# Two-layer encoder with pooling, grouped attention, gated merge and convolutional MLP

A Trainium2 kernel in Tile, and a series of changes to it. Each change is traced through the code, then its result is given.

For each of two layers the kernel forms values, a windowed pooling branch, three groups of attention heads, a gated merge of the two branches, an output projection and a gated MLP, with residual sums kept in `h`. The class `Weights` loads raw weight tiles, splits each piece into a high and a low float32r part in five rotating slots or, where `use` names a slot, in a tag of `big`, and hands the pieces out in order, so that PE builds each product from three passes. The SBUF pool `big` has one slot per tag, so a tag such as "gates", "k0" or "q0" passes from one tile to the next only when the earlier tile's last access is done; the PSUM pools `acc` and `mmp` have four slots each. Through the projection and attention part `manual_schedule` keeps PE, ACT and DVE in source order, and `step`, called once per weight piece by each `by_tokens` that is given it, places the attention functions listed in `steps` between the matmuls.

## The inputs

The reference program's inputs, by name, type and shape:

~~~text
x: float32 [1, 256, 1024]
w_in: float32 [2, 1024, 7680]
w_pool: float32 [2, 4, 256, 256]
pool_scale: float32 [2, 1024]
w_a: float32 [2, 1024, 1024]
w_b: float32 [2, 512, 1024]
w_o: float32 [2, 1024, 1024]
norm1: float32 [2, 1024]
norm2: float32 [2, 1024]
w_up: float32 [2, 1024, 5632]
conv_w: float32 [2, 3, 2816]
conv_b: float32 [2, 2816]
w_down: float32 [2, 2816, 1024]
rel_bias: float32 [32, 12]
norm_f: float32 [1024]
~~~

## The kernel

This version passes the check below. Parts that the changes do not touch are left out, as marked.

~~~python
from contextlib import ExitStack
import numpy as np
import concourse.bass as bass
import concourse.tile as tile
from concourse import mybir
from concourse._compat import with_exitstack
from concourse.masks import make_identity
F32 = mybir.dt.float32
F32R = mybir.dt.float32r
AF = mybir.ActivationFunctionType
ALU = mybir.AluOpType
AX = mybir.AxisListType
PE, ACT, DVE = mybir.EngineType.PE, mybir.EngineType.Activation, mybir.EngineType.DVE
P = 128
D = 1024
S = 256
DEPTH = 2
KD = D // P
HD = 128
HPG = 4
NG = 3
NH = HPG * NG
AW = NH * HD
DFF = 2816
NF = DFF // P
EPS = 1e-6
NEG = -(2.0**100)
WINDOWS = (2, 4, 8, 16)
PAD = 8
C_Q, C_K, C_V, C_GP, C_GA = 1024, 1024 + AW, 1024 + 2 * AW, 1024 + 3 * AW, 2048 + 3 * AW
NT = 5
WARM = ((P,) * 6, (P // 2,), (P, P // 2))
BLOCKS = ((0, 1), (2, 4), (3, 5))
NQ = NF // 4
LAG = 6
HALF_GROUPS = {4: (3, 0), 8: (3, 1), 12: (4, 0), 14: (4, 1)}
HALVES = (slice(0, 512), slice(512, D))
SEGMENTS = (HALVES, (slice(0, 512), slice(512, 768), slice(768, D)))
def _buckets(rel):
    n = -rel
    ret = (n < 0).astype(np.int32) * 16
    n = np.abs(n)
    large = 8 + (np.log(np.maximum(n, 1) / 8) / np.log(1024 / 8) * 8).astype(np.int32)
    large = np.minimum(large, 15)
    return (ret + np.where(n < 8, n, large)).astype(np.int32)
# ... lines 46 to 58 left out
def _runs(n):
    t = _bias_table()[:32].reshape(32, NT, 256)[:, n]
    runs = []
    for b in range(32):
        places = np.nonzero(t[b])[0]
        if len(places):
            step = int(places[1] - places[0]) if len(places) > 1 else 1
            assert (np.diff(places) == step).all()
            runs.append((b, int(places[0]), len(places), step))
    return runs
def _edge_table():
    rows = []
    for w in WINDOWS:
        h = w // 2
        left = [w / (i + h) for i in range(h)]
        right = [w / (S - i + h) for i in range(S - h + 1, S)]
        rows.append(left + right + [1.0] * (16 - w + 1))
    return np.asarray(rows, np.float32).reshape(1, 64)
class Weights:
    RAW, BUFS, LOOK = 3, 5, 3
    def __init__(self, tc, pool, idle):
        self.tc, self.nc, self.pool, self.idle = tc, tc.nc, pool, idle
        self.loads, self.pieces = [], []
        self.n_loaded, self.n_split, self.n_got = 0, 0, 0
        self.look = self.LOOK
        self.raw, self.split = {}, {}
        self.live = set()
        self.behind, self.later = (), []
        self.last = [None, None]
        self.loads_behind = {}
        self.n_scaled, self.gains = 0, None
    def add(self, src, shape, cuts, tag=None):
        n = len(self.loads)
        self.loads.append((src, shape, tag))
        return [(n, cut, c_shape) for cut, c_shape in cuts]
    def use(self, pieces, slots=()):
        slots = list(slots) + [None] * len(pieces)
        self.pieces += [p + (slot,) for p, slot in zip(pieces, slots)]
    def load(self, upto):
        while self.n_loaded < min(upto, len(self.loads)):
            if self.n_loaded not in self.raw:
                self.load_one(self.n_loaded)
            self.n_loaded += 1
    def load_one(self, n):
        src, shape, tag = self.loads[n]
        if tag is None:
            t = self.pool.tile([P, *shape], F32, tag="raw", bufs=self.RAW, name=f"raw{n}")
        else:
            t = self.idle.tile([P, *shape], F32, tag=tag, name=f"raw{n}")
        held = self.loads_behind.get(n)
        with self.tc.issue_after(held.ins) if held else ExitStack():
            for columns, some in src if isinstance(src, list) else ((slice(None), src),):
                self.last_load = self.nc.sync.dma_start(out=t[:, :, columns], in_=some)
        self.raw[n] = t
    def load_by(self, n):
        src, shape, tag = self.loads[self.n_loaded]
        t = self.pool.tile([P, *shape], F32, tag="raw", bufs=self.RAW, name=f"raw{self.n_loaded}")
        self.raw[self.n_loaded] = t
        self.n_loaded += 1
        step = shape[0] // n
        for c in range(0, shape[0], step):
            self.nc.sync.dma_start(out=t[:, c : c + step], in_=src[:, c : c + step])
            yield
    def queue_behind(self, insts, n, first=0):
        first = max(first, self.n_split)
        self.later = self.later[-3:] + [(insts, range(first, first + n))]
        self.behind = insts
# ... lines 126 to 144 left out
    def open_next(self):
        nc, i = self.nc, self.n_split
        n, cut, shape, slot = self.pieces[i]
        if slot is None:
            self.live.add(i)
            h, l = (
                self.pool.tile([P, *shape], F32R, tag=tag, bufs=self.BUFS, name=f"{tag}{i}")
                for tag in ("wh", "wl")
            )
        else:
            tag, part, of = (*slot, 0, 1)[:3]
            if part == 0:
                self.shared = self.idle.tile([P, of, 2, *shape], F32R, tag=tag, name=f"{tag}{i}")
# ... lines 158 to 161 left out
        if i >= self.n_scaled:
            def make(n):
                if n == 0:
                    inst = nc.scalar.copy(out=h, in_=src)
                else:
                    inst = nc.vector.tensor_sub(out=l, in0=src, in1=h.bitcast(F32))
                self.last[n] = inst
                return inst
            return [(lambda: make(0), lambda: make(1))]
        def scaled(j):
            k = (i * shape[0] + j) % KD
            g = self.gains[:, k : k + 1]
            return (
                lambda: nc.scalar.activation(h[:, j], src[:, j], AF.Copy, scale=g),
                lambda: nc.vector.scalar_tensor_tensor(
                    out=l[:, j], in0=src[:, j], scalar=g, in1=h[:, j].bitcast(F32),
                    op0=ALU.mult, op1=ALU.subtract,
                ),
                lambda: nc.vector.tensor_scalar_mul(h[:, j], src[:, j], g),
            )
        return [scaled(j) for j in range(shape[0])]
    def get(self):
        i = self.n_got
        self.n_got += 1
        self._split(i + 1 + self.look)
        return i, self.split[i]
    def after_splits(self):
        queued = ExitStack()
        for inst in self.last:
            queued.enter_context(self.tc.issue_after(inst.ins))
        return queued
    def free(self, i):
        self.live.discard(i)
@with_exitstack
def encoder(ctx, tc, x, w_in, w_pool, pool_scale, w_a, w_b, w_o, norm1, norm2, w_up, conv_w,
            conv_b, w_down, rel_bias, norm_f, onehot, edges, out):
    nc = tc.nc
    const = ctx.enter_context(tc.tile_pool(name="const", bufs=1))
    wpool = ctx.enter_context(tc.tile_pool(name="weights", bufs=1))
    big = ctx.enter_context(tc.tile_pool(name="big", bufs=1))
    sm = ctx.enter_context(tc.tile_pool(name="small", bufs=2))
    acc = ctx.enter_context(tc.tile_pool(name="acc", bufs=4, space=bass.MemoryType.PSUM))
    mmp = ctx.enter_context(tc.tile_pool(name="mmp", bufs=4, space=bass.MemoryType.PSUM))
    dram = ctx.enter_context(tc.tile_pool(name="dram", bufs=1, space=bass.MemoryType.DRAM))
    W = Weights(tc, wpool, big)
    def cols(w, c0):
        src = w[:, c0 : c0 + 256].rearrange("(k p) c -> p k c", p=P)
        return W.add(
            src, (8, 256), [((lambda t, j=j: t[:, :, j * P : (j + 1) * P]), (8, P)) for j in (0, 1)]
        )
    def rows(w, r0, n=2, c0=0, width=1024, tag=None, pieces=2):
        src = w[r0 : r0 + n * P, c0 : c0 + width].rearrange("(k p) c -> p k c", p=P)
        h = n // pieces
        return W.add(
            src, (n, width), [((lambda t, j=j: t[:, j * h : (j + 1) * h, :]), (h, width)) for j in range(pieces)],
            tag,
        )
    def pairs_of_heads(l, r0, base, pairs):
# ... lines 220 to 230 left out
        )
    first_up = []
    for l in range(DEPTH):
        for g in range(NG):
# ... lines 235 to 260 left out
        for c in range(4):
            W.use(rows(w_o[l], c * 256))
        first_up.append((len(W.pieces), len(W.loads)))
        slots = (("v1",), ("ybig",), ("at2",))
        for j in range(2):
# ... lines 266 to 283 left out
    h = const.tile([P, 2, D], F32, name="h")
    xv = x[0].rearrange("(m t) d -> m t d", t=2)
    def gain(src):
        g = sm.tile([P, D], F32, tag="gain", bufs=1, name="gain")
        nc.sync.dma_start(out=g, in_=src.partition_broadcast(P))
        return g
    ident = const.tile([P, P], F32, name="ident")
    mhalf = const.tile([P, 1], F32, name="mhalf")
    gcol = const.tile([P, KD], F32, name="gcol")
    def begin():
        rows8 = sm.tile([KD, P], F32, tag="gain", bufs=1, name="grows")
        nc.scalar.dma_start(out=rows8, in_=norm1[0].rearrange("(k p) -> k p", p=P))
        first, second = W.load_by(4), W.load_by(2)
        def part_of_x(t, n):
            nc.sync.dma_start(out=h[:, t, HALVES[n]], in_=xv[:, t, HALVES[n]])
# ... lines 299 to 311 left out
        ps = mmp.tile([P, P], F32, tag="mm", name="gain_ps")
# ... lines 313 to 315 left out
        ps = mmp.tile([P, P], F32, tag="mm", name="warm_ps")
        warm(ps, ones, WARM[1])
        return lambda widths: warm(ps, ones, widths)
    def warm(ps, a, widths):
        for n in widths:
            nc.tensor.matmul(ps[:, 0:n], a, a[:, 0:n], start=True, stop=True)
    prm = const.tile([P, DEPTH, 96], F32, name="prm")
    hps = const.tile([P, DEPTH, 8], F32, name="hps")
    edge = const.tile([P, 4, 16], F32, name="edge")
    def load_params():
        nc.sync.dma_start(out=edge.rearrange("p a b -> p (a b)"), in_=edges[0].partition_broadcast(P))
        for l in range(DEPTH):
            rowst = sm.tile([96, P], F32, tag="s", name="prow")
            nc.sync.dma_start(out=rowst[0:66, :], in_=conv_w[l].rearrange("w (f p) -> (w f) p", p=P))
            nc.sync.dma_start(out=rowst[66:88, :], in_=conv_b[l].rearrange("(f p) -> f p", p=P))
            nc.sync.dma_start(out=rowst[88:96, :], in_=pool_scale[l].rearrange("(f p) -> f p", p=P))
            pt = mmp.tile([P, 512], F32, tag="mm", name="prm_ps")
            nc.tensor.transpose(pt[:, :96], rowst, ident[:96, :96])
            nc.vector.tensor_copy(prm[:, l, :], pt[:, :96])
            nc.vector.tensor_scalar_mul(hps[:, l, :], prm[:, l, 88:96], 0.5)
    bt = const.tile([P, HPG, NT * P], F32, name="bt")
    def build_bias():
        rbt = sm.tile([HPG, NG, 32], F32, tag="rb", bufs=1, name="rbt")
        fsb = big.tile([HPG, NT, 256], F32, tag="m2", name="fsb")
# ... lines 340 to 347 left out
        for n, g in ((0, 0), (1, 0), (3, 1), (4, 2)):
            for b, j, count, step in _runs(n):
                nc.gpsimd.tensor_copy(
                    fsb[:, n, j : j + (count - 1) * step + 1 : step],
                    rbt[:, g, b : b + 1].to_broadcast([HPG, count]),
                )
# ... lines 354 to 356 left out
        fd = dram.tile([1, HPG * NT * 256], F32, name="fd")
# ... lines 358 to 362 left out
    def bias_of(t, hh):
        b = bt[:, hh]
        (pstep, pn), _ = b.ap
        blocks, first = (-2 * P, 4 * P - 1) if t == 0 else (-3 * P, 5 * P - 1)
        return bass.AP(b.tensor, b.offset + first, [[pstep, pn], [blocks, 2], [-1, 256]])
    class Norm:
        def __init__(self, fin, ahead=None):
            self.fin, self.ahead = fin, ahead
            self.xn = big.tile([P, 2, D], F32, tag="xn", name="xn")
            self.ss = [sm.tile([P, 4], F32, tag="ss", name="ss") for _ in range(2)]
        def add(self, t, n, cc, ps=None):
            ss = self.ss[t]
            if ps is not None:
                nc.vector.tensor_add(out=h[:, t, cc], in0=ps, in1=h[:, t, cc])
            junk = sm.tile([P, 512], F32, tag="s", name="junk")
# ... lines 378 to 380 left out
            )
            if self.ahead is not None:
                nc.vector.tensor_mul(out=self.xn[:, t, cc], in0=h[:, t, cc], in1=self.ahead[:, cc])
            if n == 0:
# ... lines 385 to 387 left out
            if cc.stop == D:
                r = sm.tile([P, 1], F32, tag="rstd", name="rstd")
# ... lines 390 to 392 left out
    def to_channels(x2, psum, g):
        tag = "acc" if psum is acc else "mm"
        def fin(t, r, xn):
            for n in range(4):
                cc = slice(n * 256, (n + 1) * 256)
                nc.vector.scalar_tensor_tensor(
                    out=xn[:, cc], in0=h[:, t, cc], scalar=r[:, 0:1], in1=g[:, cc],
                    op0=ALU.mult, op1=ALU.mult,
                )
            for n in range(2):
                pt = psum.tile([P, 4, P], F32, tag=tag, name="xt_ps")
                ks = slice(4 * n, 4 * n + 4)
                for k in range(4):
                    c0 = (4 * n + k) * P
                    nc.tensor.transpose(pt[:, k, :], xn[:, c0 : c0 + P], ident)
                oh, ol = (x2[:, ks, part, t, :] for part in (0, 1))
                last = [
                    nc.scalar.copy(out=oh, in_=pt),
                    nc.vector.tensor_sub(out=ol, in0=pt, in1=oh.bitcast(F32)),
                ]
                if n == 0:
                    yield
            if t == 1:
                W.queue_behind(last, 6)
        return fin
    ov = out[0].rearrange("(m t) d -> m t d", t=2)
    def store(t, r, xn):
        nc.vector.tensor_scalar_mul(xn[:, 0:512], xn[:, 0:512], r[:, 0:1])
        nc.sync.dma_start(out=ov[:, t, 0:512], in_=xn[:, 0:512])
        nc.scalar.mul(out=xn[:, 512:], in_=xn[:, 512:], mul=r[:, 0:1])
        nc.sync.dma_start(out=ov[:, t, 512:], in_=xn[:, 512:])
        yield
    class LastNorm(Norm):
        def add(self, t, n, cc, ps):
            if not (t and cc.stop == D):
                return super().add(t, n, cc, ps)
            ss = self.ss[t]
            junk = sm.tile([P, 512], F32, tag="s", name="junk")
            nc.scalar.activation(
# ... lines 432 to 434 left out
            r = sm.tile([P, 1], F32, tag="rstd", name="rstd")
# ... lines 436 to 438 left out
        def finish(self, t, r, xn):
            first, rest = HALVES
            nc.vector.tensor_scalar_mul(xn[:, rest], xn[:, rest], r[:, 0:1])
            nc.sync.dma_start(out=ov[:, t, rest], in_=xn[:, rest])
            nc.scalar.mul(out=xn[:, first], in_=xn[:, first], mul=r[:, 0:1])
            nc.scalar.dma_start(out=ov[:, t, first], in_=xn[:, first])
            yield
    turns = {"rest": False}
    def two_sums(x2, nk, *chunks):
        wide, rests = ([(c, k, kind) for c in chunks for k in range(nk)] for kind in (True, False))
        first = rests if turns["rest"] else wide
        last = wide if turns["rest"] else rests
        for steps in (first, last):
            for (ps, wh, wl), k, kind in steps:
                out, w, x = (ps, wh, x2[:, k]) if kind else (ps[:, 1], wl, x2[:, k, 0])
                nc.tensor.matmul(
                    out, w(k), x, start=(steps is first and k == 0),
                    stop=(steps is last and k == nk - 1), skip_group_check=turns["rest"],
                )
        turns["rest"] = not turns["rest"]
    ready = []
    def proj(x2, n=1):
        if not ready:
            pieces = [W.get() for _ in range(n)]
            ps = [mmp.tile([P, 2, S], F32, tag="mm", name="proj_ps") for _ in range(n)]
# ... lines 464 to 474 left out
    def halves(a):
        return a.rearrange("p (t m) -> p t m", t=2)
    def in_order(a):
        return a.rearrange("p (m t) -> p t m", t=2)
    def add_up(out, sums):
        nc.scalar.copy(out=out, in_=sums[1])
        nc.vector.tensor_add(out=out, in0=sums[0], in1=out)
    def row_mm(ps, ah, al, wh, wl, first, last, on):
        nc.tensor.matmul(ps, ah, wh, start=first, stop=False, skip_group_check=on)
        nc.tensor.matmul(ps, ah, wl, start=False, stop=False, skip_group_check=on)
        nc.tensor.matmul(ps, al, wh, start=False, stop=last, skip_group_check=on)
    def residual_mm(parts, n, done, hold=4, fill=None, whole=False):
        ps = [[acc.tile([P, 512], F32, tag="acc", name="res_ps") for _ in range(2)] for _ in range(2)]
        def one(part, ps_, t, cc, start, stop, on=False):
            ah, al, wh, wl = part
            row_mm(ps_, ah[:, t], al[:, t], wh[:, 0, cc], wl[:, 0, cc], start, stop, on)
        held = []
        for k in range(n):
            ah, al = parts(k)
            i, (wh, wl) = W.get()
            part = (ah, al, wh, wl)
# ... lines 496 to 503 left out
            else:
                held.append((i, part))
            yield
        if whole:
            cc = SEGMENTS[1][-1]
            rest = mmp.tile([P, D - cc.start], F32, tag="mm", name="res2_ps")
            nc.vector.tensor_add(out=rest, in0=ps[1][1][:, cc.start - 512 :], in1=h[:, 1, cc])
        then, half = None, None
        for t in range(2):
            for m, cc in enumerate(SEGMENTS[t]):
                c, c0 = divmod(cc.start, 512)
                res = ps[t][c][:, c0 : c0 + cc.stop - cc.start]
                if c0:
                    if whole:
                        res = rest
                    else:
                        nc.vector.tensor_add(out=h[:, t, cc], in0=res, in1=h[:, t, cc])
                        res = mmp.tile([P, cc.stop - cc.start], F32, tag="mm", name="res2_ps")
                for j, (i, part) in enumerate(held):
                    one(part, res, t, cc, c0 != 0 and j == 0 and not whole, j == hold - 1, whole and t * c == 1)
                if half:
                    run(half)
                    half = None
                if then and m:
                    half = then()
                    next(half)
                    then = None
                then = done(t, m, cc, res) or then
        if half:
            run(half)
        rest = fill() if fill else None
        half = then()
        next(half)
        if rest:
# ... lines 538 to 541 left out
    def run(gen):
        for _ in gen:
            pass
    def v_tile():
        return acc.tile([P, 512], F32, tag="acc", name="v_ps")
    def v_sum(ps, x2, t, n, piece, last=3):
        _, (wh, wl) = piece
        passes = [(0, wh, 0), (0, wl, 0), (1, wh, 0), (0, wh, 1), (0, wl, 1), (1, wh, 1)]
        for m, (part, w, j) in enumerate(passes):
            nc.tensor.matmul(
                ps, x2[:, 2 * n + j, part, t, :], w[:, j, :], start=(n + m == 0),
                stop=(n == last and m == 5),
            )
    def by_tokens(x2, n, at_once=1, then=None, ps=None, begin=0, end=None,
                  ahead=None):
        if ps is None:
            ps = [mmp.tile([P, 512], F32, tag="mm", name="t_ps") for _ in range(2)]
        for i0 in range(begin, n if end is None else end, at_once):
            if ahead:
                next(ahead)
            held = [W.get() for _ in range(at_once)]
            for t in range(2):
                for i, piece in enumerate(held, i0):
                    v_sum(ps[t], x2, t, i, piece, n - 1)
            for i, _ in held:
                W.free(i)
            if then:
                then()
        return ps
    def to_chunks(rows, y, z, parts):
        turned = nc.vector.transpose(out=y.rearrange("p q c j -> p c q j"), in_=rows)
        d = dram.tile([P, 4, P], F32, tag="turned", bufs=4, name="turned")
        nc.sync.dma_start(out=d, in_=y.rearrange("p q c j -> p q (c j)"))
        for q in range(4):
            there = nc.sync.dma_start(
                out=z[32 * q : 32 * q + 32].rearrange("p a c j -> p a (c j)"),
                in_=d[:, q].rearrange("(a i) x -> i a x", a=4),
            )
        hi, lo = (p.rearrange("p c (a j) -> p a c j", a=4) for p in parts)
        made = nc.scalar.copy(out=hi, in_=z), nc.vector.tensor_sub(out=lo, in0=z, in1=hi.bitcast(F32))
        return turned, there, made
    def cross(rows, y, z, name, after=None):
# ... lines 584 to 586 left out
        d = dram.tile([2 * P, 4, P], F32, tag=name, bufs=2, name=name)
# ... lines 588 to 596 left out
    def two_parts(tag, name):
        return big.tile([P, KD, 2, 2, P], F32R, tag=tag, name=name)
    def begin_values_of_x():
        more = begin()
        W.gains = gcol
        raw_x = [
            big.tile([P, KD, 2, P], F32R, tag=tag, name=name) for tag, name in (("xn", "xuh"), ("q1", "xul"))
        ]
        xuh, xul = raw_x
        ss = [sm.tile([P, 4], F32, tag="ss", name="ss") for _ in range(2)]
        rs = [sm.tile([P, 1], F32, tag="rstd", name="rstd") for _ in range(2)]
        def turn_x(ts, c0, n):
            ks = slice(c0, c0 + n)
            pt = mmp.tile([P, n, len(ts), P], F32, tag="mm", name="xt_ps")
# ... lines 611 to 616 left out
            def keep():
                nc.scalar.copy(out=xuh[:, ks, tt, :], in_=pt)
                nc.vector.tensor_sub(
                    out=xul[:, ks, tt, :], in0=pt, in1=xuh[:, ks, tt, :].bitcast(F32)
                )
            return keep
        def square(t, n):
            cc = HALVES[n]
            junk = sm.tile([P, 512], F32, tag="p", bufs=3, name="junk")
# ... lines 626 to 639 left out
        def whole(n, tag):
            ks = slice(4 * n, 4 * n + 4)
            f = big.tile([P, 4, 2, P], F32, tag=tag, name="xu")
            nc.vector.tensor_add(out=f, in0=xuh[:, ks].bitcast(F32), in1=xul[:, ks].bitcast(F32))
            return f
        ps = [v_tile() for _ in range(2)]
        chunks, pieces = {}, []
        def split(k):
            if k % 2 == 0:
                pieces.append(W.n_split)
                chunks[k], chunks[k + 1] = W.open_next()
            return chunks[k]
        def product(t, k, kind):
            wh, wl = W.split[pieces[k // 2]]
            a, w = {"hh": (xuh, wh), "lh": (xul, wh), "hl": (xuh, wl)}[kind]
            first = k == 0 and kind == "hh"
            last = k == KD - 1 and kind == ("lh" if t else "hl")
            return nc.tensor.matmul(ps[t], a[:, k, t, :], w[:, k % 2, :], start=first, stop=last)
        def both(k):
            hi, lo, _ = split(k)
            hi()
            return lo()
        def products(*steps):
            for t, k, kinds in steps:
                for kind in kinds:
                    last = product(t, k, kind)
            return last
        every = ("hh", "lh", "hl")
        keep = turn_x((0,), 0, 2)
# ... lines 669 to 699 left out
        products((1, 4, every), (0, 5, every))
        f0 = whole(0, "q0")
        both(6)
        products((1, 5, every), (0, 6, every))
        both(7)
        products((1, 6, every), (0, 7, every))
        f1 = whole(1, "k0")
        pe = products((1, KD - 1, ("hh", "hl", "lh")))
        W.load(6)
        W.n_got = W.n_split
        for _ in range(4):
            for hi, lo, *_ in W.open_next():
                act, dve = hi(), lo()
        W.queue_behind((act, dve, pool), 4)
        return rs, raw_x, (f0, f1), ps, pe
    def first_values(rs, raw_x, fs, done, pe, keep_values):
        xuh, xul = raw_x
        x2 = two_parts("x", "x2")
        rows = mmp.tile([P, 2, P], F32, tag="mm", name="r_ps")
# ... lines 719 to 721 left out
        for k in range(0, KD, 2):
# ... lines 723 to 728 left out
            oh, ol = (x2[:, k : k + 2, part] for part in (0, 1))
            nc.scalar.copy(out=oh, in_=f)
            nc.vector.tensor_sub(out=ol, in0=f, in1=oh.bitcast(F32))
        ps = done
# ... lines 733 to 749 left out
    for l in range(DEPTH):
        vh = big.tile([P, 2, 512], F32R, tag="v0", name="vh")
        vl = big.tile([P, 2, 512], F32R, tag="gates", name="vl")
        v = big.tile([P, 2, 2 * 512], F32, tag="v1", name="v")
        def keep_values(t, g, ps, r=None):
            out = v[:, t, (g - 1) * 512 : g * 512] if g else vh[:, t]
            if r is None:
                nc.scalar.copy(out=out, in_=ps)
                if g == 0:
                    nc.vector.tensor_sub(out=vl[:, t], in0=ps, in1=vh[:, t].bitcast(F32))
# ... lines 760 to 788 left out
        pl2 = [
            big.tile([P, KD // 2, 2, 2, P], F32R, tag=tag, name="pl2") for tag in ("ybig", "xn")
        ]
        pooled = {}
        for gi in range(3, -1, -1):
            w = WINDOWS[gi]
            u = sm.tile([P, 2, S + 2 * PAD], F32, tag="u", name="u")
# ... lines 796 to 804 left out
            while sh < w:
                nxt = sm.tile([P, 2, S + 2 * PAD], F32, tag="us", name="us")
# ... lines 807 to 819 left out
                nc.vector.tensor_mul(out=cur[:, :, r], in0=cur[:, :, r], in1=e)
            pd = sm.tile([P, 2, S], F32, tag="us", name="pd")
            nc.vector.scalar_tensor_tensor(
                out=pd, in0=cur[:, :, o : o + S], scalar=1.0 / w, in1=u[:, :, PAD : PAD + S],
                op0=ALU.mult, op1=ALU.subtract,
            )
            both = pl2[gi // 2][:, gi % 2 * 2 : gi % 2 * 2 + 2]
            ph, pl = both[:, :, 0], both[:, :, 1]
            pd = pd.rearrange("p k (m t) -> p k t m", t=2)
            nc.scalar.copy(out=ph, in_=pd)
            nc.vector.tensor_sub(out=pl, in0=pd, in1=ph.bitcast(F32))
            pooled[gi] = both
        def pool_out(po2):
            for j in range(2):
                i, (wh, wl) = W.get()
                for gg in range(2):
                    for oc in range(2):
                        ps = mmp.tile([P, 2, S], F32, tag="mm", name="pool_ps")
                        cc = slice(oc * P, (oc + 1) * P)
                        two_sums(
                            pooled[2 * j + gg], 2,
                            (ps, lambda k: wh[:, 2 * gg + k, cc], lambda k: wl[:, 2 * gg + k, cc]),
                        )
                        c = 4 * j + 2 * gg + oc
                        sc = hps[:, l, c : c + 1]
                        po = sm.tile([P, 2, P], F32, tag="u", name="po")
                        nc.scalar.mul(out=po, in_=halves(ps[:, 1]), mul=sc)
                        nc.vector.scalar_tensor_tensor(
                            out=po, in0=halves(ps[:, 0]), scalar=sc, in1=po, op0=ALU.mult, op1=ALU.add
                        )
                        nc.scalar.copy(out=po2[:, c, 0], in_=po)
                        nc.vector.tensor_sub(out=po2[:, c, 1], in0=po, in1=po2[:, c, 0].bitcast(F32))
                    if gg:
                        W.free(i)
                    yield
        q = big.tile([P, 2, 4, 2, P], F32, tag="q1", name="q")
        kk = big.tile([P, 2, 2 * 4, 4, 32], F32, tag="k1", name="k")
        probs, turned, ptiles = {}, {}, {}
        def scores(hh):
            pss, rest = [], []
            ql, kl = (lows[hh // 2][:, j, hh % 2] for j in range(2))
            for t in range(2):
                ps = acc.tile([P, 512], F32, tag="acc", name="s_ps")
# ... lines 863 to 867 left out
                for g in (1, 2):
# ... lines 869 to 872 left out
                    )
                pss.append(ps)
            for t in range(2):
                s = sm.tile([P, 512], F32, tag="s", name="s")
# ... lines 877 to 881 left out
                nm = sm.tile([P, 1], F32, tag="nm", name="nm")
                nc.vector.tensor_reduce(out=nm, in_=s, axis=AX.X, op=ALU.max, negate=True)
                z = sm.tile([P, 1], F32, tag="z", name="z")
                p = sm.tile([P, 512], F32, tag="p", bufs=3, name="p")
                nc.scalar.activation(p, s, AF.Exp, bias=nm[:, 0:1], accum_out=z)
                rest.append((p, z))
            for t, (p, z) in enumerate(rest):
                rz = sm.tile([P, 1], F32, tag="rz", name="rz")
# ... lines 890 to 894 left out
        def start_turn(hh):
            y = sm.tile([P, 2, 4, 4, 32], F32, tag="gain", bufs=1, name="turning")
            turned[hh] = turned_p[:, hh % 2]
            cross([probs[hh, t] for t in range(2)], y, turned[hh], "turning")
        def turn(hh):
            z = turned[hh]
            pth = sm.tile([P, 2, 2, P], F32R, tag="pth", bufs=1, name="pth")
            ptl = sm.tile([P, 2, 2, P], F32R, tag="us", name="ptl")
            hi, lo = (p.rearrange("p c t (a j) -> p (t a) c j", j=32) for p in (pth, ptl))
            nc.scalar.copy(out=hi, in_=z[:, :, 0:2])
            nc.vector.tensor_sub(out=lo, in0=z[:, :, 0:2], in1=hi.bitcast(F32))
            ptiles[hh] = pth, ptl, z
        def weigh(hh):
            pth, ptl, pt = ptiles[hh]
            ps = acc.tile([P, 2, P], F32, tag="acc", name="o_ps")
# ... lines 910 to 919 left out
                    )
            oh, ol = at2[:, hh, 0], at2[:, hh, 1]
            nc.scalar.copy(out=oh, in_=ps)
            nc.vector.tensor_sub(out=ol, in0=ps, in1=oh.bitcast(F32))
        def parts(which):
            hi = (qh, kh)[which]
            for half in range(2):
                a = kk[:, 1 - which, :, 2 * half : 2 * half + 2].rearrange("p a c j -> p c a j")
                h_, l_ = (
                    b.rearrange("p c t (a j) -> p c (t a) j", j=32)
                    for b in (hi[:, 2 * half : 2 * half + 2], lows[half][:, which])
                )
                nc.scalar.copy(out=h_, in_=a)
                nc.vector.tensor_sub(out=l_, in0=a, in1=h_.bitcast(F32))
        def bring(half):
            a = tmp[:, 0].rearrange("p (a c j) -> p c a j", a=8, c=4)
            nc.scalar.copy(out=q[:, half].rearrange("p c t (a j) -> p c (t a) j", j=32), in_=a)
        steps = {
            9: ((parts, 0),),
            13: ((parts, 1),),
            17: ((bring, 0),),
            21: ((scores, 0), (start_turn, 0)),
            24: ((scores, 1), (start_turn, 1)),
            25: ((bring, 1),),
            28: ((turn, 0),),
            29: ((weigh, 0), (scores, 2), (start_turn, 2)),
            30: ((turn, 1),),
            31: ((weigh, 1), (scores, 3), (start_turn, 3)),
            36: ((turn, 2),),
            37: ((weigh, 2),),
            38: ((turn, 3),),
            39: ((weigh, 3), (W.load_one, first_up[l][1])),
        }
        places = iter(range(40))
        def step():
            for f, hh in steps.pop(next(places), ()):
                f(hh)
        in_order_of_source = ExitStack()
        in_order_of_source.enter_context(tc.manual_schedule(engines={PE, ACT, DVE}))
        W.look = W.LOOK + 1
        tmp = big.tile([P, 2, 1024], F32, tag="at2", name="qk_rows")
        po2 = None
        for n in range(6):
            block, which = divmod(n, 2)
            if n == 1:
                po2 = two_parts("m2", "po2")
            ps = by_tokens(x2, 4, then=step, ahead=pool_out(po2) if n == 1 else None)
            y = tmp[:, 1].rearrange("p (t q c j) -> p t q c j", t=2, q=4, c=4)
            if n in (2, 4):
                z = tmp[:, 0].rearrange("p (a c j) -> p a c j", a=8, c=4)
            else:
                z = kk[:, (1, 0, None, 0, None, 1)[n]]
            cross(ps, y, z, "crossing")
            if n == 1:
                highs = big.tile([P, 2, HPG, 2, P], F32R, tag="xn", name="highs")
                qh, kh = highs[:, 0], highs[:, 1]
                lows = [
                    big.tile([P, 2, 2, 2, P], F32R, tag=f"{tag}0", name="lows") for tag in "qk"
                ]
                turned_p = big.tile([P, 2, 2 * 4, 4, 32], F32, tag="ybig", name="turned_p")
        at2 = big.tile([P, HPG, 2, 2, P], F32R, tag="at2", name="at2")
        pa = []
        for n in range(2):
            ps = by_tokens(po2, 4, then=step)
            pa.append(big.tile([P, 2, 512], F32, tag=("q0", "k0")[n], name="pa"))
            for t in range(2):
                nc.scalar.copy(out=pa[n][:, t], in_=ps[t])
        def gate(tag):
            ps = by_tokens(x2, 4, then=step if steps else None)
            th = big.tile([P, 2, 512], F32, tag=tag, name="gates")
            for t in range(2):
                nc.scalar.activation(th[:, t], ps[t], AF.Tanh, scale=0.5)
            return th
        for n in range(2):
            th = gate("q1")
            for t in range(2):
                nc.vector.scalar_tensor_tensor(
                    out=pa[n][:, t], in0=th[:, t], scalar=1.0, in1=pa[n][:, t],
                    op0=ALU.add, op1=ALU.mult,
                )
        assert not steps
        W.look = W.LOOK
        in_order_of_source.close()
        g2 = gain(norm2[l])
        m2 = big.tile([P, 2, KD, 2, P], F32R, tag="m2", name="m2")
        mh, ml = m2[:, 0], m2[:, 1]
        piece, load = first_up[l]
        made = None
        turned_rows = big.tile([P, 2, 2, 4, 4, 32], F32, tag="xn", name="turned")
        for n, cc in enumerate(HALVES):
            th = gate("gates")
            ps = by_tokens(at2, 2, 2)
            ks = slice(4 * n, 4 * n + 4)
            y = turned_rows[:, n]
            z = big.tile([P, 2, 4, 4, 32], F32, tag=("q1", "v0")[n], name="merged")
            for t in range(2):
                with tc.issue_after((turning if t else made[1]).ins) if n + t else ExitStack():
                    nc.vector.scalar_tensor_tensor(
                        out=th[:, t], in0=th[:, t], scalar=1.0, in1=ps[t], op0=ALU.add, op1=ALU.mult
                    )
                    nc.vector.tensor_add(out=th[:, t], in0=th[:, t], in1=pa[n][:, t])
                turning, there, made = to_chunks(
                    th[:, t], y[:, t], z[:, t], (mh[:, ks, t], ml[:, ks, t])
                )
                if n and t == 0:
                    W.loads_behind[load + 1] = there
                    W.queue_behind(made, 2, piece + 2)
            if n == 0:
                W.queue_behind((turning,), 1)
                W.loads_behind.update({load - 2: there, load - 1: there})
                W.queue_behind(made, 5, piece - 5)
            else:
                W.loads_behind[load + 2] = there
                W.queue_behind((turning,), 5, piece - 5)
        x2 = two_parts("x", "x2")
        norm = Norm(to_channels(x2, acc, g2))
        entry = []
        def begin_mlp():
            ps, held = v_tile(), [W.get() for _ in range(4)]
            for n in range(3):
                v_sum(ps, x2, 0, n, held[n])
            entry.extend((held, ps))
            return lambda: v_sum(ps, x2, 0, 3, held[3])
        run(residual_mm(lambda k: (mh[:, k], ml[:, k]), KD, norm.add, fill=begin_mlp))
        g1 = gain(norm1[l + 1] if l + 1 < DEPTH else norm_f)
        acth, actl = (
            [
                big.tile([P, n, 2, P], F32R, tag=f"{tag}{j}", name=f"act{tag}{j}")
# ... lines 1048 to 1052 left out
        zg = big.tile([P, 2, 8, 4, 32], F32, tag="v1", name="zg")
        zga = big.tile([P, 2, 8, 4, 32], F32, tag="xn", name="zga")
        z_of = [zg[:, 0], zg[:, 1], zga[:, 0]]
        za = zga[:, 1]
        def to_z(ps, z, after):
            y = big.tile([P, 2, 4, 4, 32], F32, tag="v0", name="crossing")
            cross(ps, y, z, "crossing", after)
        def of_chunk(z, i):
            return z[:, :, i].rearrange("p (t a) j -> p t a j", t=2)
        def by_halves(n):
            ps = by_tokens(x2, 4, end=2)
            yield
            by_tokens(x2, 4, ps=ps, begin=2)
            to_z(ps, z_of[n % 3], W.last[1])
            yield
        held, ps0 = entry
# ... lines 1069 to 1075 left out
        def up(f):
            w0, w1, w2, b = (prm[:, l, j * NF + f : j * NF + f + 1] for j in range(4))
            a = sm.tile([P, S], F32, tag="u", name="a")
            if f < 4:
                nc.scalar.copy(
                    out=a.rearrange("p (a j t) -> p t a j", t=2, j=32), in_=of_chunk(za, f)
                )
# ... lines 1083 to 1086 left out
            y = sm.tile([P, S], F32, tag="s", name="y")
# ... lines 1088 to 1095 left out
            g = sm.tile([P, 2, P], F32, tag="p", bufs=3, name="g")
# ... lines 1097 to 1099 left out
            y2 = sm.tile([P, S], F32, tag="us", name="y2")
# ... lines 1101 to 1119 left out
            ah, al = (x[n >= HPG][:, n - HPG * (n >= HPG)] for x in (acth, actl))
            nc.scalar.copy(out=ah, in_=g)
            nc.vector.tensor_sub(out=al, in0=g, in1=ah.bitcast(F32))
            acts[f] = (ah, al)
        late = {}
        begun = []
        def begin_values():
            ps, held = v_tile(), [W.get() for _ in range(4)]
            for n in range(3):
                v_sum(ps, x2, 0, n, held[n])
            begun.extend((held, ps))
            return lambda: v_sum(ps, x2, 0, 3, held[3])
# ... lines 1132 to 1147 left out
        if l + 1 < DEPTH:
            x2 = two_parts("x", "x2")
            late["norm"] = Norm(to_channels(x2, mmp, g1))
        else:
            late["norm"] = LastNorm(store, g1)
        run(down)
_INS = ['x', 'w_in', 'w_pool', 'pool_scale', 'w_a', 'w_b', 'w_o', 'norm1', 'norm2', 'w_up', 'conv_w',
        'conv_b', 'w_down', 'rel_bias', 'norm_f']
_OUTS = [((1, S, D), 'float32')]
def kernel(**inputs):
# ... lines 1158 to 1164 left out
    for name, a in given.items():
        arrays[f"in_{name}_dram"] = a
        args.append(
            nc.dram_tensor(f"in_{name}_dram", a.shape, mybir.dt.from_np(a.dtype), kind="ExternalInput").ap()
        )
    for i, (shape, dtype) in enumerate(_OUTS):
        dt = mybir.dt.from_np(np.dtype(dtype))
        args.append(nc.dram_tensor(f"out_{i}_dram", shape, dt, kind="ExternalOutput").ap())
# ... lines 1173 to 1178 left out
~~~

## The check

Each version is built for the chip and then run in the instruction-level simulator with its race detector on. The run must end, and the outputs must be finite and agree with the reference within bounds. A version can fail by a data race (a PSUM bank conflict among them), a semaphore race, a deadlock, NaN or inf, wrong values, a read of memory that it has not written, or a refusal by the build. The simulator fills memory that was never written with NaN and refuses most reads of bytes that still belong to an earlier tile. Tile gives a tile its slot at its first write; tiles of one tag take their slots in the order in which the code first writes them, while other ready work may be reordered; a deadlock over slots is found when the kernel is built.

## Change 1, to the kernel above

~~~diff
--- before.py
+++ after.py
@@ -411,6 +411,8 @@
                     nc.vector.tensor_sub(out=ol, in0=pt, in1=oh.bitcast(F32)),
                 ]
                 if n == 0:
+                    if t == 0:
+                        W.queue_behind(last, 1)
                     yield
             if t == 1:
                 W.queue_behind(last, 6)
@@ -834,7 +836,7 @@
                 i, (wh, wl) = W.get()
                 for gg in range(2):
                     for oc in range(2):
-                        ps = mmp.tile([P, 2, S], F32, tag="mm", name="pool_ps")
+                        ps = acc.tile([P, 2, S], F32, tag="acc", name="pool_ps")
                         cc = slice(oc * P, (oc + 1) * P)
                         two_sums(
                             pooled[2 * j + gg], 2,
@@ -938,19 +940,19 @@
             9: ((parts, 0),),
             13: ((parts, 1),),
             17: ((bring, 0),),
-            21: ((scores, 0), (start_turn, 0)),
-            24: ((scores, 1), (start_turn, 1)),
-            25: ((bring, 1),),
-            28: ((turn, 0),),
-            29: ((weigh, 0), (scores, 2), (start_turn, 2)),
-            30: ((turn, 1),),
-            31: ((weigh, 1), (scores, 3), (start_turn, 3)),
-            36: ((turn, 2),),
-            37: ((weigh, 2),),
-            38: ((turn, 3),),
-            39: ((weigh, 3), (W.load_one, first_up[l][1])),
+            24: ((scores, 0), (start_turn, 0)),
+            26: ((scores, 1), (start_turn, 1)),
+            27: ((bring, 1),),
+            31: ((turn, 0), (scores, 2)),
+            32: ((weigh, 0), (start_turn, 2)),
+            33: ((turn, 1), (scores, 3)),
+            34: ((weigh, 1), (start_turn, 3)),
+            39: ((turn, 2),),
+            40: ((weigh, 2),),
+            41: ((turn, 3),),
+            42: ((weigh, 3), (W.load_one, first_up[l][1])),
         }
-        places = iter(range(40))
+        places = iter(range(44))
         def step():
             for f, hh in steps.pop(next(places), ()):
                 f(hh)
@@ -981,7 +983,7 @@
         pa = []
         for n in range(2):
             ps = by_tokens(po2, 4, then=step)
-            pa.append(big.tile([P, 2, 512], F32, tag=("q0", "k0")[n], name="pa"))
+            pa.append(big.tile([P, 2, 512], F32, tag=("q0", "gates")[n], name="pa"))
             for t in range(2):
                 nc.scalar.copy(out=pa[n][:, t], in_=ps[t])
         def gate(tag):
@@ -997,17 +999,18 @@
                     out=pa[n][:, t], in0=th[:, t], scalar=1.0, in1=pa[n][:, t],
                     op0=ALU.add, op1=ALU.mult,
                 )
-        assert not steps
-        W.look = W.LOOK
-        in_order_of_source.close()
-        g2 = gain(norm2[l])
         m2 = big.tile([P, 2, KD, 2, P], F32R, tag="m2", name="m2")
         mh, ml = m2[:, 0], m2[:, 1]
         piece, load = first_up[l]
         made = None
         turned_rows = big.tile([P, 2, 2, 4, 4, 32], F32, tag="xn", name="turned")
         for n, cc in enumerate(HALVES):
-            th = gate("gates")
+            th = gate("k0")
+            if n == 0:
+                assert not steps
+                W.look = W.LOOK
+                in_order_of_source.close()
+                g2 = gain(norm2[l])
             ps = by_tokens(at2, 2, 2)
             ks = slice(4 * n, 4 * n + 4)
             y = turned_rows[:, n]
~~~

The change moves pool_ps to acc, puts pa[1] in "gates" and the later th in "k0", delays attention steps, keeps manual order through the first merge gate, and queues one more split. Two things are to be checked: whether every weigh that reads vl can run before pa[1] first writes "gates", and whether scores has finished with lows in "k0" before th is written there.

`vl` has `tag="gates"` in `big`, where bufs=1. `step` runs once per piece: six projections take places 0 to 23, the two `by_tokens(po2, 4, then=step)` take 24 to 31, the two `gate("q1")` take 32 to 39, and the first merge gate takes 40 to 43. pa[1] is first written by `nc.scalar.copy(out=pa[n][:, t], in_=ps[t])` right after place 31, while the weighs stand at 32, 34, 40 and 42.

`manual_schedule` keeps ACT in source order. The pa[1] copy waits for the one "gates" slot. `vl`, a part of the values that weigh's matmuls (in lines left out) read, keeps that slot until weigh(3) has read it. weigh(3) takes `ptiles[3]`, which turn(3) at place 41 fills with `nc.scalar.copy(out=hi, in_=z[:, :, 0:2])`. That copy is an ACT instruction behind the waiting one, so the circle is closed.

In "k0", `ql, kl` come from `lows[hh // 2]`, so scores(2) and scores(3) use lows[1] at places 31 and 33, and th follows place 43. That order is right, but ACT never gets past pa[1].

Verdict: it deadlocks.

Result: the version deadlocked.

~~~text
DeadlockException: Deadlock detected!
Tile raw32_1745 (needed by I-1746, InstDMACopy from kernel.py::111) is waiting for a slot of tag 'raw' of pool 'weights' (bufs=3); all of that tag's slots are held by raw29_1544, raw30_1578, raw31_1653.
Tile pa_1644 (needed by I-1645, InstTensorCopy from kernel.py::988) is waiting for a slot of tag 'gates' of pool 'big' (bufs=1); all of that tag's slots are held by vl_84.
Tile v182_2256 (needed by I-2257, InstTensorCopy from kernel.py::165) is waiting for a slot of tag 'v1' of pool 'big' (bufs=1); all of that tag's slots are held by v_85.
Tile ybig83_2261 (needed by I-2262, InstTensorCopy from kernel.py::165) is waiting for a slot of tag 'ybig' of pool 'big' (bufs=1); all of that tag's slots are held by turned_p_1055.
[cut]
~~~

## Change 2, to the kernel above

~~~diff
--- before.py
+++ after.py
@@ -981,7 +981,7 @@
         pa = []
         for n in range(2):
             ps = by_tokens(po2, 4, then=step)
-            pa.append(big.tile([P, 2, 512], F32, tag=("q0", "k0")[n], name="pa"))
+            pa.append(big.tile([P, 2, 512], F32, tag=("q0", "gates")[n], name="pa"))
             for t in range(2):
                 nc.scalar.copy(out=pa[n][:, t], in_=ps[t])
         def gate(tag):
~~~

The change moves pa[1] from tag "k0" to tag "gates" and leaves the order of steps as it was. Two things are to be checked: whether the last weigh that reads vl can run before pa[1] first writes "gates", and whether the last read of pa[1] can come before gate("gates") first writes th in that slot.

The six projections use places 0 to 23 of `step`, the two `by_tokens(po2, 4, then=step)` places 24 to 31, and the two `gate("q1")` places 32 to 39. weigh(2) and weigh(3) stand at 37 and 39. The copies into pa[1] are written right after place 31, and "gates" is one slot of `big`, held by `vl`.

ACT runs in source order here. The first pa[1] copy waits for `vl` to be released. The release waits for weigh(3), which takes `ptiles[3]`. turn(3) at place 38 makes those with `nc.scalar.copy(out=hi, in_=z[:, :, 0:2])`, an ACT instruction behind the pa[1] copy. Each waits for the other, with one slot and none free.

pa[1] is last read by `in1=pa[n][:, t]` at n = 1 of the merge loop, while th of n = 0 is first written to "gates" before that. This is a second circle, but it is met only after pa[1] holds the slot, and pa[1] never gets it.

Verdict: it deadlocks.

Result: the version deadlocked.

~~~text
DeadlockException: Deadlock detected!
Tile raw32_1767 (needed by I-1768, InstDMACopy from kernel.py::111) is waiting for a slot of tag 'raw' of pool 'weights' (bufs=3); all of that tag's slots are held by raw29_1544, raw30_1636, raw31_1733.
Tile pa_1724 (needed by I-1725, InstTensorCopy from kernel.py::986) is waiting for a slot of tag 'gates' of pool 'big' (bufs=1); all of that tag's slots are held by vl_84.
Tile v182_2256 (needed by I-2257, InstTensorCopy from kernel.py::165) is waiting for a slot of tag 'v1' of pool 'big' (bufs=1); all of that tag's slots are held by v_85.
Tile ybig83_2261 (needed by I-2262, InstTensorCopy from kernel.py::165) is waiting for a slot of tag 'ybig' of pool 'big' (bufs=1); all of that tag's slots are held by turned_p_1055.
[cut]
~~~

## Change 3, to the kernel above

~~~diff
--- before.py
+++ after.py
@@ -411,6 +411,8 @@
                     nc.vector.tensor_sub(out=ol, in0=pt, in1=oh.bitcast(F32)),
                 ]
                 if n == 0:
+                    if t == 0:
+                        W.queue_behind(last, 1)
                     yield
             if t == 1:
                 W.queue_behind(last, 6)
@@ -834,7 +836,7 @@
                 i, (wh, wl) = W.get()
                 for gg in range(2):
                     for oc in range(2):
-                        ps = mmp.tile([P, 2, S], F32, tag="mm", name="pool_ps")
+                        ps = acc.tile([P, 2, S], F32, tag="acc", name="pool_ps")
                         cc = slice(oc * P, (oc + 1) * P)
                         two_sums(
                             pooled[2 * j + gg], 2,
@@ -934,23 +936,28 @@
         def bring(half):
             a = tmp[:, 0].rearrange("p (a c j) -> p c a j", a=8, c=4)
             nc.scalar.copy(out=q[:, half].rearrange("p c t (a j) -> p c (t a) j", j=32), in_=a)
+        pa, pa_ps = [], []
+        def keep_pa(n):
+            pa.append(big.tile([P, 2, 512], F32, tag=("q0", "k0")[n], name="pa"))
+            for t in range(2):
+                nc.scalar.copy(out=pa[n][:, t], in_=pa_ps[n][t])
         steps = {
-            9: ((parts, 0),),
-            13: ((parts, 1),),
-            17: ((bring, 0),),
-            21: ((scores, 0), (start_turn, 0)),
-            24: ((scores, 1), (start_turn, 1)),
-            25: ((bring, 1),),
-            28: ((turn, 0),),
-            29: ((weigh, 0), (scores, 2), (start_turn, 2)),
-            30: ((turn, 1),),
-            31: ((weigh, 1), (scores, 3), (start_turn, 3)),
-            36: ((turn, 2),),
-            37: ((weigh, 2),),
-            38: ((turn, 3),),
-            39: ((weigh, 3), (W.load_one, first_up[l][1])),
+            11: ((parts, 0),),
+            15: ((parts, 1),),
+            19: ((bring, 0),),
+            24: ((scores, 0), (start_turn, 0)),
+            26: ((scores, 1), (start_turn, 1)),
+            28: ((bring, 1),),
+            31: ((turn, 0), (scores, 2)),
+            32: ((weigh, 0), (start_turn, 2)),
+            33: ((turn, 1), (scores, 3), (keep_pa, 1)),
+            34: ((weigh, 1), (start_turn, 3)),
+            39: ((turn, 2),),
+            40: ((weigh, 2),),
+            41: ((turn, 3),),
+            42: ((weigh, 3), (W.load_one, first_up[l][1])),
         }
-        places = iter(range(40))
+        places = iter(range(44))
         def step():
             for f, hh in steps.pop(next(places), ()):
                 f(hh)
@@ -978,12 +985,10 @@
                 ]
                 turned_p = big.tile([P, 2, 2 * 4, 4, 32], F32, tag="ybig", name="turned_p")
         at2 = big.tile([P, HPG, 2, 2, P], F32R, tag="at2", name="at2")
-        pa = []
         for n in range(2):
-            ps = by_tokens(po2, 4, then=step)
-            pa.append(big.tile([P, 2, 512], F32, tag=("q0", "k0")[n], name="pa"))
-            for t in range(2):
-                nc.scalar.copy(out=pa[n][:, t], in_=ps[t])
+            pa_ps.append(by_tokens(po2, 4, then=step))
+            if n == 0:
+                keep_pa(n)
         def gate(tag):
             ps = by_tokens(x2, 4, then=step if steps else None)
             th = big.tile([P, 2, 512], F32, tag=tag, name="gates")
@@ -997,17 +1002,18 @@
                     out=pa[n][:, t], in0=th[:, t], scalar=1.0, in1=pa[n][:, t],
                     op0=ALU.add, op1=ALU.mult,
                 )
-        assert not steps
-        W.look = W.LOOK
-        in_order_of_source.close()
-        g2 = gain(norm2[l])
         m2 = big.tile([P, 2, KD, 2, P], F32R, tag="m2", name="m2")
         mh, ml = m2[:, 0], m2[:, 1]
         piece, load = first_up[l]
         made = None
         turned_rows = big.tile([P, 2, 2, 4, 4, 32], F32, tag="xn", name="turned")
         for n, cc in enumerate(HALVES):
-            th = gate("gates")
+            th = gate("k0")
+            if n == 0:
+                assert not steps
+                W.look = W.LOOK
+                in_order_of_source.close()
+                g2 = gain(norm2[l])
             ps = by_tokens(at2, 2, 2)
             ks = slice(4 * n, 4 * n + 4)
             y = turned_rows[:, n]
~~~

The change moves pool_ps to acc, delays attention steps, copies pa[1] in a step through keep_pa, puts the merge th in "k0", extends manual order through its first gate, and queues one more split. Two things are to be checked: whether pa_ps[1] can hold its "mm" slots until keep_pa without blocking gate, and whether pa[1]'s last read can precede th's first write in "k0".

Each `by_tokens` takes two "mm" tiles of the four in `mmp`. keep_pa(0) follows place 27 and empties the first pair, so pa_ps[1] and the first `gate("q1")` make four tiles. scores, weigh and now pool_ps take `acc` tiles. keep_pa(1) stands at place 33, inside that gate's places 32 to 35, and reads pa_ps[1] before the second `gate("q1")` needs a pair. It also follows scores(3), the last user of lows[1] in "k0". The first place holds.

pa[1] then owns the single "k0" slot. Its last read is `nc.vector.tensor_add(out=th[:, t], in0=th[:, t], in1=pa[n][:, t])` at n = 1 of the merge loop. `gate("k0")` runs at n = 0 and again at n = 1, and tiles of one tag are first written in that order.

The Tanh write of th at n = 0 waits for pa[1] to leave. pa[1] leaves after the add at n = 1. That add reads the th of n = 1, whose first write in "k0" comes after the th of n = 0. The circle closes on one slot.

Verdict: it deadlocks.

Result: the version deadlocked.

~~~text
DeadlockException: Deadlock detected!
Tile gain_2420 (needed by I-2421, InstDMACopy from kernel.py::288) is waiting for a slot of tag 'gain' (without tag= or offset=, a tile's tag is its name) of pool 'small' (bufs=1); all of that tag's slots are held by gain_1989.
Tile gates_1985 (needed by I-1986, InstActivation from kernel.py::996) is waiting for a slot of tag 'k0' of pool 'big' (bufs=1); all of that tag's slots are held by pa_1738.
Tile raw38_2068 (needed by I-2069, InstDMACopy from kernel.py::111) is waiting for a slot of tag 'raw' of pool 'weights' (bufs=3); all of that tag's slots are held by raw35_1889, raw36_1940, raw37_1997.
Tile t_ps_2046 (needed by I-2052, InstMatmult from kernel.py::553) is waiting for a slot of tag 'mm' of pool 'mmp' (bufs=4); all of that tag's slots are held by t_ps_1883, t_ps_1884, t_ps_1991, t_ps_1992.
[cut]
~~~

## Change 4, to the kernel above

~~~diff
--- before.py
+++ after.py
@@ -411,6 +411,8 @@
                     nc.vector.tensor_sub(out=ol, in0=pt, in1=oh.bitcast(F32)),
                 ]
                 if n == 0:
+                    if t == 0:
+                        W.queue_behind(last, 1)
                     yield
             if t == 1:
                 W.queue_behind(last, 6)
@@ -1008,6 +1010,11 @@
         turned_rows = big.tile([P, 2, 2, 4, 4, 32], F32, tag="xn", name="turned")
         for n, cc in enumerate(HALVES):
             th = gate("gates")
+            if n == 0:
+                assert not steps
+                W.look = W.LOOK
+                in_order_of_source.close()
+                g2 = gain(norm2[l])
             ps = by_tokens(at2, 2, 2)
             ks = slice(4 * n, 4 * n + 4)
             y = turned_rows[:, n]
~~~

The change queues one weight split behind the first half of to_channels and repeats the assert, the W.look reset, in_order_of_source.close() and the g2 load after the first merge gate. Two things are to be checked: whether the split queued behind last is needed by nothing that last waits for, and whether the first g2 tile frees the single "gain" slot for the second.

`queue_behind` sets `first = max(first, self.n_split)`, so the new call names one piece that has not been opened. `last` is the copy and the subtraction of `pt`, made by transposes of xn from the t = 0 sums. Those sums read pieces returned by `W.get()`, which hands out `self.split[i]`, so their indices lie below `n_split`. The queued split is written later in the code than `last` and all that `last` waits for, so the added edge points only to earlier instructions.

The places of `step` number 24 + 8 + 8 = 40, and the last key is 39, so `assert not steps` holds both times. The second `in_order_of_source.close()` meets an empty ExitStack, and `W.look` gets the value it has.

The first g2 has one access, its own DMA, because the name is rebound before `Norm(to_channels(x2, acc, g2))`. A tile's release depends on its accessors alone, so the "gain" slot is free once that DMA has landed. The second DMA then loads the same `norm2[l]`, and this is the tile that is read.

Verdict: it passes the check.

Result: the version passed the check.

## Change 5, on top of change 4

~~~diff
--- before.py
+++ after.py
@@ -411,8 +411,6 @@
                     nc.vector.tensor_sub(out=ol, in0=pt, in1=oh.bitcast(F32)),
                 ]
                 if n == 0:
-                    if t == 0:
-                        W.queue_behind(last, 1)
                     yield
             if t == 1:
                 W.queue_behind(last, 6)
@@ -1009,7 +1007,7 @@
         made = None
         turned_rows = big.tile([P, 2, 2, 4, 4, 32], F32, tag="xn", name="turned")
         for n, cc in enumerate(HALVES):
-            th = gate("gates")
+            th = gate("k0")
             if n == 0:
                 assert not steps
                 W.look = W.LOOK
~~~

The change removes the additional queue_behind call in to_channels and moves the merge loop's th from tag "gates" to tag "k0". Two things are to be checked: whether the splits keep a workable order with only the queue_behind at t == 1 left in to_channels, and whether the last read of pa[1] can come before gate("k0") first writes th.

The remaining call, `W.queue_behind(last, 6)` at t == 1, sets `first = max(first, self.n_split)`. It names pieces that are not opened yet, behind a copy and a subtraction already written whose sums read pieces from earlier `W.get()` calls. Those edges run from later instructions to earlier ones, so the first place holds.

pa[1] is `big.tile([P, 2, 512], F32, tag=("q0", "k0")[n], name="pa")` with n = 1, and `big` gives "k0" one slot. After the second `gate("q1")` its values are scaled in place, and its last read is `in1=pa[n][:, t]` in the merge loop at n = 1. In that loop `th = gate("k0")` stands at the head of both n = 0 and n = 1.

The first Tanh write of th at n = 0 needs the slot that pa[1] holds. pa[1] is released by the `tensor_add` at n = 1. That add takes th of n = 1 as in0, and this tile's first write in "k0" follows the one of n = 0. Three tiles want one slot in an order that their reads forbid. The manual order is already closed, but the circle lies in data and slots alone.

Verdict: it deadlocks.

Result: the version deadlocked.

~~~text
DeadlockException: Deadlock detected!
Tile gain_2422 (needed by I-2423, InstDMACopy from kernel.py::288) is waiting for a slot of tag 'gain' (without tag= or offset=, a tile's tag is its name) of pool 'small' (bufs=1); all of that tag's slots are held by gain_1987.
Tile gates_1984 (needed by I-1985, InstActivation from kernel.py::991) is waiting for a slot of tag 'k0' of pool 'big' (bufs=1); all of that tag's slots are held by pa_1724.
Tile raw38_2070 (needed by I-2071, InstDMACopy from kernel.py::111) is waiting for a slot of tag 'raw' of pool 'weights' (bufs=3); all of that tag's slots are held by raw35_1936, raw36_1970, raw37_1999.
Tile t_ps_2048 (needed by I-2054, InstMatmult from kernel.py::551) is waiting for a slot of tag 'mm' of pool 'mmp' (bufs=4); all of that tag's slots are held by t_ps_1918, t_ps_1919, t_ps_1989, t_ps_1990.
[cut]
~~~

## Change 6, on top of change 4

~~~diff
--- before.py
+++ after.py
@@ -836,7 +836,7 @@
                 i, (wh, wl) = W.get()
                 for gg in range(2):
                     for oc in range(2):
-                        ps = mmp.tile([P, 2, S], F32, tag="mm", name="pool_ps")
+                        ps = acc.tile([P, 2, S], F32, tag="acc", name="pool_ps")
                         cc = slice(oc * P, (oc + 1) * P)
                         two_sums(
                             pooled[2 * j + gg], 2,
@@ -983,7 +983,7 @@
         pa = []
         for n in range(2):
             ps = by_tokens(po2, 4, then=step)
-            pa.append(big.tile([P, 2, 512], F32, tag=("q0", "k0")[n], name="pa"))
+            pa.append(big.tile([P, 2, 512], F32, tag=("q0", "gates")[n], name="pa"))
             for t in range(2):
                 nc.scalar.copy(out=pa[n][:, t], in_=ps[t])
         def gate(tag):
@@ -999,17 +999,13 @@
                     out=pa[n][:, t], in0=th[:, t], scalar=1.0, in1=pa[n][:, t],
                     op0=ALU.add, op1=ALU.mult,
                 )
-        assert not steps
-        W.look = W.LOOK
-        in_order_of_source.close()
-        g2 = gain(norm2[l])
         m2 = big.tile([P, 2, KD, 2, P], F32R, tag="m2", name="m2")
         mh, ml = m2[:, 0], m2[:, 1]
         piece, load = first_up[l]
         made = None
         turned_rows = big.tile([P, 2, 2, 4, 4, 32], F32, tag="xn", name="turned")
         for n, cc in enumerate(HALVES):
-            th = gate("gates")
+            th = gate("k0")
             if n == 0:
                 assert not steps
                 W.look = W.LOOK
~~~

The change moves pool_ps to acc, swaps the tags of pa[1] and the merge th to "gates" and "k0", and drops the earlier of the two closes of in_order_of_source. Two things are to be checked: whether each weigh that reads vl can run before pa[1] first writes "gates", and whether acc's four slots serve pool_ps within the manual order.

`steps` is as in the version it starts from: turn(2), weigh(2), turn(3) and weigh(3) at places 36, 37, 38 and 39. The two `by_tokens(po2, 4, then=step)` end at place 31, and the ACT copies into pa[1] come next in the source. They first write "gates", which has one slot in `big`, held by `vl` until weigh(3) has read it.

ACT keeps source order under `manual_schedule`. The pa[1] copy waits for `vl`. `vl` waits for weigh(3), weigh(3) for `ptiles[3]`, and those for turn(3)'s `nc.scalar.copy(out=hi, in_=z[:, :, 0:2])`, which sits behind the pa[1] copy on ACT. Nothing in the circle can start.

pool_ps is `[P, 2, S]` in F32, 2 KiB per partition, one of the four "acc" slots. `pool_out` makes eight of them between places 3 and 7, long before scores(0) at 21 takes "acc". Each is read by its own `nc.scalar.mul` and `scalar_tensor_tensor` directly after its sums, so the slots rotate. That place is sound; the build stops at "gates".

Verdict: it deadlocks.

Result: the version deadlocked.

~~~text
DeadlockException: Deadlock detected!
Tile raw32_1767 (needed by I-1768, InstDMACopy from kernel.py::111) is waiting for a slot of tag 'raw' of pool 'weights' (bufs=3); all of that tag's slots are held by raw29_1544, raw30_1636, raw31_1733.
Tile pa_1724 (needed by I-1725, InstTensorCopy from kernel.py::988) is waiting for a slot of tag 'gates' of pool 'big' (bufs=1); all of that tag's slots are held by vl_84.
Tile v182_2256 (needed by I-2257, InstTensorCopy from kernel.py::165) is waiting for a slot of tag 'v1' of pool 'big' (bufs=1); all of that tag's slots are held by v_85.
Tile ybig83_2261 (needed by I-2262, InstTensorCopy from kernel.py::165) is waiting for a slot of tag 'ybig' of pool 'big' (bufs=1); all of that tag's slots are held by turned_p_1055.
[cut]
~~~

## Change 7, on top of change 4

~~~diff
--- before.py
+++ after.py
@@ -411,8 +411,6 @@
                     nc.vector.tensor_sub(out=ol, in0=pt, in1=oh.bitcast(F32)),
                 ]
                 if n == 0:
-                    if t == 0:
-                        W.queue_behind(last, 1)
                     yield
             if t == 1:
                 W.queue_behind(last, 6)
@@ -836,7 +834,7 @@
                 i, (wh, wl) = W.get()
                 for gg in range(2):
                     for oc in range(2):
-                        ps = mmp.tile([P, 2, S], F32, tag="mm", name="pool_ps")
+                        ps = acc.tile([P, 2, S], F32, tag="acc", name="pool_ps")
                         cc = slice(oc * P, (oc + 1) * P)
                         two_sums(
                             pooled[2 * j + gg], 2,
@@ -936,23 +934,28 @@
         def bring(half):
             a = tmp[:, 0].rearrange("p (a c j) -> p c a j", a=8, c=4)
             nc.scalar.copy(out=q[:, half].rearrange("p c t (a j) -> p c (t a) j", j=32), in_=a)
+        pa, pa_ps = [], []
+        def keep_pa(n):
+            pa.append(big.tile([P, 2, 512], F32, tag=("q0", "k0")[n], name="pa"))
+            for t in range(2):
+                nc.scalar.copy(out=pa[n][:, t], in_=pa_ps[n][t])
         steps = {
-            9: ((parts, 0),),
-            13: ((parts, 1),),
-            17: ((bring, 0),),
-            21: ((scores, 0), (start_turn, 0)),
-            24: ((scores, 1), (start_turn, 1)),
-            25: ((bring, 1),),
-            28: ((turn, 0),),
-            29: ((weigh, 0), (scores, 2), (start_turn, 2)),
-            30: ((turn, 1),),
-            31: ((weigh, 1), (scores, 3), (start_turn, 3)),
-            36: ((turn, 2),),
-            37: ((weigh, 2),),
-            38: ((turn, 3),),
-            39: ((weigh, 3), (W.load_one, first_up[l][1])),
+            11: ((parts, 0),),
+            15: ((parts, 1),),
+            19: ((bring, 0),),
+            24: ((scores, 0), (start_turn, 0)),
+            26: ((scores, 1), (start_turn, 1)),
+            28: ((bring, 1),),
+            31: ((turn, 0), (scores, 2)),
+            32: ((weigh, 0), (start_turn, 2)),
+            33: ((turn, 1), (scores, 3), (keep_pa, 1)),
+            34: ((weigh, 1), (start_turn, 3)),
+            39: ((turn, 2),),
+            40: ((weigh, 2),),
+            41: ((turn, 3),),
+            42: ((weigh, 3), (W.load_one, first_up[l][1])),
         }
-        places = iter(range(40))
+        places = iter(range(44))
         def step():
             for f, hh in steps.pop(next(places), ()):
                 f(hh)
@@ -980,12 +983,10 @@
                 ]
                 turned_p = big.tile([P, 2, 2 * 4, 4, 32], F32, tag="ybig", name="turned_p")
         at2 = big.tile([P, HPG, 2, 2, P], F32R, tag="at2", name="at2")
-        pa = []
         for n in range(2):
-            ps = by_tokens(po2, 4, then=step)
-            pa.append(big.tile([P, 2, 512], F32, tag=("q0", "k0")[n], name="pa"))
-            for t in range(2):
-                nc.scalar.copy(out=pa[n][:, t], in_=ps[t])
+            pa_ps.append(by_tokens(po2, 4, then=step))
+            if n == 0:
+                keep_pa(n)
         def gate(tag):
             ps = by_tokens(x2, 4, then=step if steps else None)
             th = big.tile([P, 2, 512], F32, tag=tag, name="gates")
@@ -999,10 +1000,6 @@
                     out=pa[n][:, t], in0=th[:, t], scalar=1.0, in1=pa[n][:, t],
                     op0=ALU.add, op1=ALU.mult,
                 )
-        assert not steps
-        W.look = W.LOOK
-        in_order_of_source.close()
-        g2 = gain(norm2[l])
         m2 = big.tile([P, 2, KD, 2, P], F32R, tag="m2", name="m2")
         mh, ml = m2[:, 0], m2[:, 1]
         piece, load = first_up[l]
~~~

The change removes the additional queue_behind, moves pool_ps to acc, delays attention steps, copies pa[1] through keep_pa inside a step, and closes in_order_of_source only after the first merge gate. Two things are to be checked: whether pa_ps[1] and gate's sums fit mmp's four slots until keep_pa runs, and whether weigh(3) reads vl before th first writes "gates".

Each `by_tokens` takes two of the four "mm" slots. keep_pa(0) comes after place 27, so the reads of pa_ps[0] stand in the source before the sums of pa_ps[1] at 28 to 31. The first `gate("q1")` takes the other pair at places 32 to 35: four tiles, four slots. scores, weigh and pool_ps use `acc`. The delayed parts(1) at 15 and bring(0) at 19 still run inside the `by_tokens` whose `cross` then overwrites `kk[:, 0]` and `tmp[:, 0]`, and start_turn(2) and start_turn(3) still follow weigh(0) and weigh(1), whose `turned_p` halves they reuse. keep_pa(1) at place 33 empties pa_ps[1] before the second `gate("q1")` writes its pair at 36. It stands after scores(3) in the same step, so lows[1] has had its last use when pa[1] enters "k0".

The merge loop's first `gate("gates")` finds keys 40, 41 and 42 left, so `then=step if steps else None` passes `step`, and places 40 to 43 run inside its `by_tokens`. weigh(3) is at 42, and turn(3), which feeds it, at 41. th's Tanh follows place 43 in source order, so its wait on `vl` is for earlier work only.

`range(44)` covers the places, and the assert and close come after them. The removed `queue_behind` took away only an ordering edge. pa[1] in "k0" and th in "gates" do not meet.

Verdict: it passes the check.

Result: the version passed the check.
